# A change to a kernel

A Trainium2 kernel in Tile for eight cores. Each change is traced through the code before it is run; then its result is given, and at the end why.

## The inputs

From the reference program:

~~~python
D_MODEL = 1024
BATCH = 1
SEQ = 1024
DEPTH = 1
N_META = 16
ROPE_THETA = 10000.0
EPS = 1e-6
BLOCK_Q = 128
MLA_HEADS = 8
MLA_Q_RANK = 256
MLA_KV_RANK = 128
MLA_NOPE_DIM = 64
MLA_ROPE_DIM = 32
MLA_QK_DIM = MLA_NOPE_DIM + MLA_ROPE_DIM
MLA_V_DIM = 64
DSA_HEADS = 8
DSA_HEAD_DIM = 64
IDX_HEADS = 8
IDX_DIM = 64
TOPK_MAX = 256
MIX_WIDTH = MLA_HEADS * MLA_V_DIM + DSA_HEADS * DSA_HEAD_DIM
IN_SIZES = (MLA_Q_RANK, MLA_KV_RANK, MLA_ROPE_DIM,
            DSA_HEADS * DSA_HEAD_DIM, DSA_HEADS * DSA_HEAD_DIM, DSA_HEADS * DSA_HEAD_DIM,
            IDX_HEADS * IDX_DIM, IDX_DIM, IDX_HEADS)
C_IN = sum(IN_SIZES)
D_FF_RAW = -(-8 * D_MODEL // 3)
D_FF = -(-D_FF_RAW // 256) * 256
kernel_name = 'hybrid_mla_dsa_meta_layer'
_drawn_inputs = setup_float32
def setup_float32(seed: int = 0) -> dict:
    key = jax.random.key(0)
    ks = jax.random.split(key, 16)
    f32 = jnp.float32
    def w(k, shape, fan_in):
        return jax.random.normal(k, shape, f32) * (fan_in ** -0.5)
    def g(k, shape):
        return 1.0 + 0.02 * jax.random.normal(k, shape, f32)
    return {
        'x': jax.random.normal(ks[0], (BATCH, SEQ, D_MODEL), f32),
        'meta_tokens': jax.random.normal(ks[1], (N_META, D_MODEL), f32),
        'attn_norm_g': g(ks[2], (DEPTH, D_MODEL)),
        'w_in': w(ks[3], (DEPTH, D_MODEL, C_IN), D_MODEL),
        'mla_q_norm_g': g(ks[4], (DEPTH, MLA_Q_RANK)),
        'w_uq': w(ks[5], (DEPTH, MLA_Q_RANK, MLA_HEADS * MLA_QK_DIM), MLA_Q_RANK),
        'mla_kv_norm_g': g(ks[6], (DEPTH, MLA_KV_RANK)),
        'w_ukv': w(ks[7], (DEPTH, MLA_KV_RANK, MLA_HEADS * (MLA_NOPE_DIM + MLA_V_DIM)), MLA_KV_RANK),
        'w_o': w(ks[8], (DEPTH, MIX_WIDTH, D_MODEL), MIX_WIDTH),
        'ffn_norm_g': g(ks[9], (DEPTH, D_MODEL)),
        'w_gate': w(ks[10], (DEPTH, D_MODEL, D_FF), D_MODEL),
        'w_up': w(ks[11], (DEPTH, D_MODEL, D_FF), D_MODEL),
        'w_down': w(ks[12], (DEPTH, D_FF, D_MODEL), D_FF),
        'final_norm_g': g(ks[13], (D_MODEL,)),
    }
def setup_float32(seed=0):
    import zlib
    import numpy as np
    out = dict(_drawn_inputs(seed))
    spreads = {}
    factors = {'attn_norm_g': 5.028,
     'mla_q_norm_g': 8.0,
     'mla_kv_norm_g': 8.0,
     'ffn_norm_g': 3.887,
     'final_norm_g': 2.744}
    for name, (base, spread) in spreads.items():
        noise = np.random.default_rng([zlib.crc32(name.encode()), seed]).standard_normal(out[name].shape)
        drawn = base * np.exp(spread * noise) if base else spread * noise
        out[name] = __import__('jax').numpy.asarray(drawn.astype(out[name].dtype))
    for name, factor in factors.items():
        out[name] = (out[name] * factor).astype(out[name].dtype)
    return out
def setup_inputs():
    return {k: jnp.asarray(v).astype(jnp.bfloat16) for k, v in setup_float32(0).items()}
~~~

## The kernel

This version passes the check below. Parts that the changes do not touch are left out, as marked.

~~~python
import ml_dtypes
import numpy as np
import concourse.bass as bass
from concourse import mybir
F32 = mybir.dt.float32
BF16 = mybir.dt.bfloat16
F16 = mybir.dt.float16
I32 = mybir.dt.int32
ALU = mybir.AluOpType
AF = mybir.ActivationFunctionType
AX = mybir.AxisListType
NEG = -1.0e30
EPS = 1e-6
NCORE = 8
NROUND = 7
def input_shard_spec():
    return {}
def _tables():
    def cs(pos, half):
        inv = np.power(np.float32(10000.0), -np.arange(half, dtype=np.float32) / np.float32(half)).astype(np.float32)
        ang = (pos.astype(np.float32)[:, None] * inv[None, :]).astype(np.float32).astype(np.float64)
        return np.cos(ang), np.sin(ang)
    def rows(pos):
        c, s = cs(pos, 32)
        c16, s16 = cs(pos, 16)
        return np.concatenate([c, c, -s, s, c16, c16, -s16, s16], axis=1)
    main = np.zeros((NCORE, 128, 256), np.float32)
    for c in range(NCORE):
        main[c, :, :192] = rows(16 + 8 * np.arange(128) + c)
        main[c, :, 192] = c
# ... lines 31 to 38 stand in the diff
    V, S, G, T, SY = nc.vector, nc.scalar, nc.gpsimd, nc.tensor, nc.sync
    x = ins["x"]
    w_in = ins["w_in"][0].rearrange("(k p) c -> p k c", p=128)
    tabs = _tables()
    t_main = nc.inline_tensor(tabs[0], name="tmain")
    t_meta = nc.inline_tensor(tabs[1], name="tmeta")
    t_eyeb = nc.inline_tensor(np.eye(128).astype(ml_dtypes.bfloat16), name="teyeb")
    t_eyeh = nc.inline_tensor(np.eye(128).astype(np.float16), name="teyeh")
    pid = SY.partition_id()
    with (
        tc.sbuf_pool(name="cst", bufs=1) as cst,
        tc.sbuf_pool(name="wt", bufs=1) as wt,
        tc.sbuf_pool(name="wk", bufs=1) as wk,
        tc.sbuf_pool(name="wk2", bufs=2) as wk2,
# ... lines 53 to 59 stand in the diff
        def f4(shape, dt=F32):
            return pf4.tile(shape, dt, name="f4", tag="f4")
        def f2(shape, dt=F32):
            return pf2.tile(shape, dt, name="f2", tag="f2")
        def b2(shape, dt=F16):
            return pb2.tile(shape, dt, name="b2", tag="b2")
        def W(shape):
            return pw.tile(shape, BF16, name="W", tag="W")
        def big(dt=F32, n=1024):
            return psb.tile([128, n], dt, name="big", tag="big")
        def sm(dt=F32, n=512):
            return pss.tile([128, n], dt, name="sm", tag="sm")
        def ac(dt=F32, n=512):
            return pss.tile([128, n], dt, name="ac", tag="ac")
        SYNC = mybir.DependencyInfo(mybir.DependencyClass.Sync, mybir.DependencyReason.DATA)
        def gate(dma, after):
            tc.add_manual_dep(dma.ins, after.ins.name, SYNC, reason="queue order")
# ... lines 77 to 83 stand in the diff
        w_ki = wt.tile([128, 8, 72], BF16, name="w_ki")
        w_qi = W([128, 8, 512])
        gkv = cst.tile([128, 128], BF16, name="gkv")
        gq = cst.tile([128, 256], BF16, name="gq")
        w_kvr = wt.tile([128, 8, 160], BF16, name="w_kvr")
        w_cqq = W([128, 3584])
        w_cq = w_cqq[:, 0:2048].rearrange("p (k c) -> p k c", k=8)
        w_uq = w_cqq[:, 2048:3584].rearrange("p (k c) -> p k c", k=2)
        w_ukv = wt.tile([128, 1024], BF16, name="w_ukv")
        SY.dma_start(out=xb[:], in_=x.rearrange("o (i c) d -> (o c) i d", c=8)[bass.ds(pid, 1), :, :].rearrange("o i d -> (o i) d"))
        SY.dma_start(out=w_ki[:], in_=w_in[:, :, 2464:2536])
        S.dma_start(out=eyeb[:], in_=t_eyeb[:, :])
        S.dma_start(out=g8[:], in_=ins["attn_norm_g"][0].rearrange("(k p) -> k p", p=128))
        S.dma_start(out=xmb[:], in_=ins["meta_tokens"][:, :])
        warm = cst.tile([128, 1], F32, name="warm")
        mhalf = cst.tile([128, 1], F32, name="mhalf")
        V.memset(mhalf[:], -0.5)
        S.activation(out=warm[:], in_=mhalf[:], func=AF.Square)
        SY.dma_start(out=tm[:], in_=t_main[bass.ds(pid, 1), :, :].rearrange("o i d -> (o i) d"))
        S.dma_start(out=eyeh[:], in_=t_eyeh[:, :])
        S.dma_start(out=tmm[:], in_=t_meta[:, :])
        SY.dma_start(out=w_qi[:], in_=w_in[:, :, 1952:2464])
        SY.dma_start(out=w_kvr[:], in_=w_in[:, :, 256:416])
        S.dma_start(out=gkv[:], in_=ins["mla_kv_norm_g"][0:1, :].to_broadcast([128, 128]))
        S.dma_start(out=gq[:], in_=ins["mla_q_norm_g"][0:1, :].to_broadcast([128, 256]))
        SY.dma_start(out=w_cq, in_=w_in[:, :, 0:256])
        w_ks, w_vs, w_qs = W([128, 8, 512]), W([128, 8, 512]), W([128, 8, 512])
        w_o = [W([128, 4, 1024]) for _ in range(2)]
        gf = cst.tile([128, 1024], BF16, name="gf")
        gfin = cst.tile([128, 1024], BF16, name="gfin")
        junk = wk.tile([128, 1040], BF16, name="junk")
        junk2 = wk.tile([128, 1040], BF16, name="junk2")
        def rstd(dst, ss, n, np_=128):
            V.tensor_scalar(out=dst, in0=ss, scalar1=1.0 / n, scalar2=EPS, op0=ALU.mult, op1=ALU.add)
            G.tensor_tensor(out=dst, in0=dst, in1=mhalf[0:np_, :], op=ALU.pow)
        st = cst.tile([128, 64], F32, name="st")
# ... lines 120 to 134 stand in the diff
        ksM = cst.tile([128, 4, 16], F16, name="ksM")
        vsM = cst.tile([128, 512], BF16, name="vsM")
        kiL = wk.tile([128, 256], F16, name="kiL")
        kvL = wk.tile([128, 256], F16, name="kvL")
        krL = wk.tile([128, 128], F16, name="krL")
        ksL = wk.tile([128, 512], F16, name="ksL")
        vsL = wk.tile([128, 512], BF16, name="vsL")
        qiT = wk.tile([128, 8, 128], F16, name="qiT", tag="qi2")
        cqT = wk.tile([128, 2, 128], F16, name="cqT")
        qT = wk.tile([128, 4, 8, 32], F16, name="qT")
        qaT = wk.tile([128, 4, 8, 32], F16, name="qaT")
        qsT = wk.tile([128, 4, 4, 2, 32], F16, name="qsT")
        wukT = wk.tile([64, 8, 128], BF16, name="wukT", tag="wk2")
        score = wk.tile([128, 1040], F32, name="score")
# ... lines 149 to 155 stand in the diff
        ms.__enter__()
        def send(slot, dst, src, pat="R p f -> S p R f", **kw):
            cc.remote_dma_broadcast_einops(dst, src, remote_sem=cc.sems[slot], repeat=pat, **kw)
            trig = cc.last_trigger
            cc.wait_inc(cc.sems[slot], 16, acquire=[dst])
            return trig
# ... lines 162 to 167 stand in the diff
        tt = f4([128, 8, 128])
        pt = sm(BF16, 1024)
        for k in range(8):
            T.transpose(pt[:, k * 128:(k + 1) * 128], xb[:, k * 128:(k + 1) * 128], eyeb[:])
        ptv = pt[:].rearrange("p (k c) -> p k c", k=8)
        S.activation(out=junk[:, 0:1024], in_=xb[:], func=AF.Square, accum_out=st[:, 0:1])
        for hf in range(2):
            c = slice(hf * 4, hf * 4 + 4)
            V.tensor_tensor(out=tt[:, c], in0=ptv[:, c], in1=gT[:, c].unsqueeze(2).to_broadcast([128, 4, 128]), op=ALU.mult)
            S.copy(out=uh[:, c, 0:128], in_=tt[:, c])
        rstd(st[:, 1:2], st[:, 0:1], 1024)
        for hf in range(2):
            c = slice(hf * 4, hf * 4 + 4)
            V.tensor_tensor(out=ul[:, c, 0:128], in0=tt[:, c], in1=uh[:, c, 0:128], op=ALU.subtract)
        def scaled(src, r, n, lo):
            V.tensor_scalar(out=diag[0:n, 0:n], in0=eyeh[0:n, 0:n], scalar1=r, scalar2=None, op0=ALU.mult)
            pr = ac()
            T.matmul(pr[:, 0:n], lhsT=onesf[0:n, :], rhs=diag[0:n, 0:n], start=True, stop=True)
            V.tensor_tensor(out=uf[:, :, lo:lo + n], in0=src, in1=pr[:, 0:n].unsqueeze(1).to_broadcast([128, 8, n]), op=ALU.mult)
        def proj(ps, w, lo, hi, both=False, meta=False, ks=range(8)):
            m = slice(128, 144) if meta else slice(0, 128)
            us = [uh, ul] if both else [uf]
            for k in ks:
                for j, u in enumerate(us):
                    T.matmul(ps, lhsT=u[:, k, m], rhs=w[:, k, lo:hi], start=(k == 0 and j == 0), stop=(k == 7 and j == len(us) - 1))
        def rope(out, src, nh, d, r, np_=128, tab=None, off=0, eng=None, add=None):
            tab = tm if tab is None else tab
            eng = eng or V
# ... lines 196 to 204 left out
            def mul(o_, i_, t_):
                if r is None:
                    eng.tensor_tensor(out=o_, in0=i_, in1=t_, op=ALU.mult)
                else:
                    eng.scalar_tensor_tensor(out=o_, in0=i_, scalar=r, in1=t_, op0=ALU.mult, op1=ALU.mult)
# ... lines 210 to 213 left out
        def ki_rows(ps, np_, meta, tab):
            rr = (stm if meta else st)[0:np_, 1:2]
            r = wk2.tile([128, 64], F32, name="kir")
            rope(r[0:np_, :].unsqueeze(1), ps[0:np_, 0:64].unsqueeze(1), 1, 64, rr, np_, tab)
            d = wk2.tile([128, 4, 64], F16, name="kid")
            rb = r[0:np_, :].unsqueeze(1).to_broadcast([np_, 2, 64])
            V.tensor_copy(d[0:np_, 0:2, :], rb)
            V.tensor_tensor(out=d[0:np_, 2:4, :], in0=rb, in1=d[0:np_, 0:2, :], op=ALU.subtract)
            return d
        def ki_T(d, np_, dst):
            p2 = sm(F16, 1024)
            dv = d[0:np_].rearrange("p a b -> p (a b)")
            for j in range(2):
                T.transpose(p2[:, j * np_:(j + 1) * np_], dv[:, j * 128:(j + 1) * 128], eyeh[0:np_, 0:np_])
            S.copy(out=dst, in_=p2[:, 0:2 * np_])
        def kv_rows(ps, np_, meta, dr, tab, so=2):
            ss = (stm if meta else st)
            S.activation(out=junk[0:np_, 0:128], in_=ps[0:np_, 0:128], func=AF.Square, accum_out=ss[0:np_, so:so + 1])
            r = wk2.tile([128, 32], F16, name="krr")
            rope(r[0:np_, :].unsqueeze(1), ps[0:np_, 128:160].unsqueeze(1), 1, 32, None, np_, tab, 128)
            rstd(ss[0:np_, so + 1:so + 2], ss[0:np_, so:so + 1], 128, np_)
            V.scalar_tensor_tensor(out=dr[0:np_, :], in0=ps[0:np_, 0:128], scalar=ss[0:np_, so + 1:so + 2], in1=gkv[0:np_, :], op0=ALU.mult, op1=ALU.mult)
            return r
        def kv_T(r, np_, dt, dr):
            p2 = sm(F16, 1024)
            T.transpose(p2[:, 0:np_], dr[0:np_, :], eyeh[0:np_, 0:np_])
            T.transpose(p2[64:96, 128:128 + np_], r[0:np_, :], eyeh[0:np_, 0:np_])
            S.copy(out=dt[:, 0:np_], in_=p2[:, 0:np_])
            S.copy(out=dt[64:96, 128:128 + np_], in_=p2[64:96, 128:128 + np_])
        def qi_rows(pq):
            qr = f2([128, 4, 64])
            rope(qr[:], pq[:, 0:256].rearrange("p (n d) -> p n d", n=4), 4, 64, st[:, 1:2])
            qd = b2([128, 4, 128])
            S.copy(out=qd[:, :, 0:64], in_=qr[:])
            V.tensor_tensor(out=qd[:, :, 64:128], in0=qr[:], in1=qd[:, :, 0:64], op=ALU.subtract)
            return qd
        def qi_T(qd, hf):
            p2 = ac(F16, 1024)
# ... lines 252 to 285 stand in the diff
        G.memset(qT[96:128], 0.0)
        def KB(t, c0):
            return t[:, :, c0:c0 + 128].rearrange("p r (b j) -> p b r j", j=16)
        KIv = [KB(KI, 0), KB(KI, 128)]
        def idx_mm(h):
            pb = big()
            for half in range(2):
                for t in range(2):
                    T.matmul(pb[:, half * 512:(half + 1) * 512], lhsT=qiT[:, h, :], rhs=KIv[t][:, half * 4:half * 4 + 4], start=(t == 0), stop=(t == 1))
            return pb
        def idx_acc(h, pb):
            rl = f4([128, 1024])
            S.activation(out=rl[:], in_=pb[:], func=AF.Relu)
            if h == 0:
                V.tensor_scalar(out=score[:, 0:1024], in0=rl[:], scalar1=st[:, 8:9], scalar2=None, op0=ALU.mult)
            else:
# ... lines 302 to 416 stand in the diff
            row = []
            for g in range(4):
                n = 256 * (g + 1)
                t = wk.tile([128, n + 128], BF16, name=f"P{par}{g}")
                G.memset(t[:, n + 16:n + 128], 0.0)
                row.append(t)
            Pb.append(row)
        G.memset(qsT[:], 0.0)
        G.memset(vsM[:], 0.0)
        sm_t = cst.tile([128, 128], F32, name="smt")
        oT = wk.tile([128, 8, 128], BF16, name="oT", tag="qi2")
        oc = wk.tile([128, 8, 128], BF16, name="oc", tag="wk2")
        dmask = cst.tile([128, 1040], BF16, name="dmask")
        KVa, KVr = KB(KV, 0), KB(KV, 128)
        KSv = [KB(KS, 128 * a) for a in range(4)]
        def chunks(g):
            return [(0, 2 * g + 2)] if g < 2 else [(0, 4), (4, 2 * g + 2)]
        def mla_q(hg, g):
            return (t[:, g, 4 * hg:4 * hg + 4, :].rearrange("p h q -> p (h q)") for t in (qaT, qT))
        def mla_s(ps, hg, g):
# ... lines 437 to 453 left out
        def mla_o(t):
            hg, g = t["hg"], t["g"]
            p2 = sm(BF16, 1024)
# ... lines 457 to 477 left out
        def dsa_o(t):
            hg, g = t["hg"], t["g"]
            p2 = sm(BF16, 1024)
# ... lines 481 to 546 left out
        def topk_begin():
            V.tensor_reduce(out=A, in_=score[:], axis=AX.X, op=ALU.max, apply_absolute_value=True)
            V.tensor_scalar(out=A, in0=A, scalar1=1.0001, scalar2=1e-20, op0=ALU.mult, op1=ALU.add)
            V.tensor_scalar(out=st[:, 17:18], in0=A, scalar1=2.0, scalar2=None, op0=ALU.mult)
            V.tensor_scalar(out=stp[:], in0=tm[:, 200:232], scalar1=A, scalar2=None, op0=ALU.mult)
            V.scalar_tensor_tensor(out=score[:, 0:1024], in0=score[:, 0:1024], scalar=st[:, 17:18], in1=mask[:], op0=ALU.add, op1=ALU.add)
            V.tensor_scalar(out=score[:, 1024:1040], in0=score[:, 1024:1040], scalar1=st[:, 17:18], scalar2=None, op0=ALU.add)
            V.tensor_copy(tv[:, 0:1], A)
            topk_trials(0)
# ... lines 556 to 558 left out
        def topk_count(n):
            V.tensor_scalar(out=junk[:], in0=score[:], scalar1=tv[:, 1:2], scalar2=None, op0=ALU.is_ge, op1=ALU.add, accum_out=cn[:, 2 * n:2 * n + 1])
            S.activation(out=junk2[:], in_=score[:], func=AF.Sign, bias=tv[:, 2:3], accum_out=cn[:, 2 * n + 1:2 * n + 2])
        def topk_step(n):
            c1, c2 = cn[:, 2 * n:2 * n + 1], cn[:, 2 * n + 1:2 * n + 2]
            V.tensor_scalar(out=c1, in0=c1, scalar1=255.5, scalar2=None, op0=ALU.is_ge)
            V.tensor_scalar(out=c2, in0=c2, scalar1=511.0 - 1040.0, scalar2=c1, op0=ALU.is_ge, op1=ALU.add)
            V.scalar_tensor_tensor(out=tv[:, 0:1], in0=c2, scalar=stp[:, n:n + 1], in1=tv[:, 0:1], op0=ALU.mult, op1=ALU.add)
            if n + 1 < NROUND:
                topk_trials(n + 1)
            else:
                V.tensor_tensor(out=tv[:, 3:4], in0=tv[:, 0:1], in1=stp[:, n:n + 1], op=ALU.add)
                V.scalar_tensor_tensor(out=tv[:, 2:3], in0=stp[:, n:n + 1], scalar=-1.0, in1=tv[:, 0:1], op0=ALU.mult, op1=ALU.subtract)
        def topk_finish():
            S.activation(out=junk2[:], in_=score[:], func=AF.Sign, bias=tv[:, 2:3], accum_out=tv[:, 4:5])
            cand = pf4.tile([128, 1040], F32, name="f4", tag="f4")
            V.scalar_tensor_tensor(out=cand[:], in0=score[:], scalar=tv[:, 3:4], in1=score[:], op0=ALU.is_lt, op1=ALU.mult)
            v8 = cst.tile([128, 8], F32, name="v8")
            V.max(out=v8[:], in_=cand[:])
            V.tensor_scalar(out=tv[:, 5:6], in0=tv[:, 4:5], scalar1=-0.5, scalar2=256.0 - 520.0, op0=ALU.mult, op1=ALU.add)
            V.tensor_scalar(out=tv[:, 5:6], in0=tv[:, 5:6], scalar1=8.0, scalar2=0.5, op0=ALU.min, op1=ALU.add)
            o8 = cst.tile([128, 8], F32, name="o8")
            V.tensor_scalar(out=o8[:], in0=tm[:, 240:248], scalar1=tv[:, 5:6], scalar2=None, op0=ALU.is_le)
            V.scalar_tensor_tensor(out=o8[:, 0:7], in0=o8[:, 1:8], scalar=-1.0, in1=o8[:, 0:7], op0=ALU.mult, op1=ALU.add)
# ... lines 583 to 632 stand in the diff
            s_max(t)
            s_exp(t)
        for i in range(8):
# ... lines 636 to 654 stand in the diff
        s_O(tiles[7])
        po = ac()
        for a in range(4):
            for b in range(2):
                h = 2 * a + b
                T.matmul(po[64 * b:64 * b + 64, a * 128:(a + 1) * 128], lhsT=w_ukv[:, h * 128 + 64:h * 128 + 128], rhs=oc[:, h, :], start=True, stop=True)
        S.copy(out=oT[:, 0:4, :].rearrange("p a b -> p (a b)"), in_=po[:])
        h1 = f4([128, 1024])
        def out_proj(k0):
            ph = big()
            for half in range(2):
                for k in range(k0, k0 + 4):
                    T.matmul(ph[:, half * 512:half * 512 + 512], lhsT=oT[:, k, :], rhs=w_o[k // 4][:, k % 4, half * 512:half * 512 + 512], start=(k == k0), stop=(k == k0 + 3))
            V.tensor_tensor(out=h1[:], in0=ph[:], in1=xb[:] if k0 == 0 else h1[:], op=ALU.add)
        meta3(1)
# ... lines 670 to 686 left out
                out_proj(0)
        s_O(tiles[15])
        cc_cm.__exit__(None, None, None)
        def rows_T(rows, dst):
            p2 = sm(BF16, 1024)
            for k in range(8):
                T.transpose(p2[:, k * 128:(k + 1) * 128], rows[:, k * 128:(k + 1) * 128], eyeb[:])
            S.copy(out=dst[:].rearrange("p a b -> p (a b)"), in_=p2[:])
        out_proj(4)
        S.activation(out=junk[:, 0:1024], in_=h1[:], func=AF.Square, accum_out=st[:, 20:21])
        rstd(st[:, 21:22], st[:, 20:21], 1024)
        u2 = b2([128, 1024], BF16)
        V.scalar_tensor_tensor(out=u2[:], in0=h1[:], scalar=st[:, 21:22], in1=gf[:], op0=ALU.mult, op1=ALU.mult)
        u2T = b2([128, 8, 128], BF16)
        rows_T(u2, u2T)
# ... lines 702 to 708 stand in the diff
            wg = W([128, 8, 512])
            wu = W([128, 8, 512])
            wd = W([128, 4, 1024])
            SY.dma_start(out=wg[:, :, 0:nb * 128], in_=wg_d[:, :, b0 * 128:(b0 + nb) * 128])
            SY.dma_start(out=wu[:, :, 0:nb * 128], in_=wu_d[:, :, b0 * 128:(b0 + nb) * 128])
            SY.dma_start(out=wd[:, 0:nb, :], in_=wd_d[:, b0:b0 + nb, :])
            pg = sm()
            pu = ac()
            for b in range(nb):
                for ps_, w in ((pg, wg), (pu, wu)):
                    for k in range(8):
                        T.matmul(ps_[:, b * 128:(b + 1) * 128], lhsT=w[:, k, b * 128:(b + 1) * 128], rhs=u2T[:, k, :], start=(k == 0), stop=(k == 7))
            sg = f2([128, 512])
            S.activation(out=sg[:, 0:nb * 128], in_=pg[:, 0:nb * 128], func=AF.Silu)
            V.tensor_tensor(out=mT[:, b0:b0 + nb, :].rearrange("p a b -> p (a b)"), in0=pu[:, 0:nb * 128], in1=sg[:, 0:nb * 128], op=ALU.mult)
            for b in range(nb):
                for half in range(2):
                    T.matmul(ph2[:, half * 512:half * 512 + 512], lhsT=mT[:, b0 + b, :], rhs=wd[:, b, half * 512:half * 512 + 512], start=(b0 + b == 0), stop=(b0 + b == 21))
        V.tensor_tensor(out=h1[:], in0=ph2[:], in1=h1[:], op=ALU.add)
        S.activation(out=junk[:, 0:1024], in_=h1[:], func=AF.Square, accum_out=st[:, 22:23])
        rstd(st[:, 23:24], st[:, 22:23], 1024)
        yo = b2([128, 1024], BF16)
        V.scalar_tensor_tensor(out=yo[:], in0=h1[:], scalar=st[:, 23:24], in1=gfin[:], op0=ALU.mult, op1=ALU.mult)
        every = [W([128, 8, 512]) for _ in range(2)]
        ms.__exit__(None, None, None)
        with tc.collective(replica_groups=groups, shared_outs=[e[:] for e in every], sems=2) as c2:
            for i, e in enumerate(every):
                c2.remote_dma_broadcast_einops(e[:], yo[:, i * 512:i * 512 + 512], remote_sem=c2.sems[i], repeat="R p f -> S p R f")
            for i, e in enumerate(every):
                c2.wait_inc(c2.sems[i], 16, acquire=[e[:]])
                SY.dma_start(out=outs[0][0].rearrange("(i r) d -> i r d", r=8)[:, :, i * 512:i * 512 + 512], in_=e[:])
~~~

## The check

Each version is built for the chip and then run in the instruction-level simulator with its race detector on. The run must end, and the outputs must be finite and agree with the reference within bounds. A version can fail by a data race, a semaphore race, a deadlock, NaN or inf, wrong values, a read of memory that it has not written, or a refusal by the build. The simulator fills memory that was never written with NaN and refuses most reads of bytes that still belong to an earlier tile. Tile gives a tile its slot at its first write; tiles of one tag take their slots in the order in which the code first writes them, while other ready work may be reordered; a deadlock over slots is found when the kernel is built.

## Change 1, to the kernel above

~~~diff
--- before.py
+++ after.py
@@ -31,8 +31,9 @@
         main[c, :, 240:248] = np.arange(1, 9)
         for n in range(32):
             main[c, :, 200 + n] = 2.0 / 3.0 ** (n + 1)
-    meta = np.zeros((16, 256), np.float32)
-    meta[:, :192] = rows(np.arange(16))
+    meta = np.zeros((128, 256), np.float32)
+    for q in range(4):
+        meta[32 * q:32 * q + 16, :192] = rows(np.arange(16))
     return main, meta
 def kernel(tc, ins, outs):
     nc = tc.nc
@@ -53,7 +54,7 @@
         tc.sbuf_pool(name="pf4", bufs=3) as pf4,
         tc.sbuf_pool(name="pf2", bufs=6) as pf2,
         tc.sbuf_pool(name="pb2", bufs=4) as pb2,
-        tc.sbuf_pool(name="pw", bufs=9) as pw,
+        tc.sbuf_pool(name="pw", bufs=11) as pw,
         tc.psum_pool(name="psb", bufs=2) as psb,
         tc.psum_pool(name="pss", bufs=2) as pss,
     ):
@@ -77,7 +78,7 @@
         xb = cst.tile([128, 1024], BF16, name="xb")
         xmb = f2([16, 1024], BF16)
         tm = cst.tile([128, 256], F32, name="tm")
-        tmm = cst.tile([16, 256], F32, name="tmm")
+        tmm = cst.tile([128, 256], F32, name="tmm")
         eyeb = cst.tile([128, 128], BF16, name="eyeb")
         eyeh = cst.tile([128, 128], F16, name="eyeh")
         g8 = cst.tile([8, 128], BF16, name="g8")
@@ -120,15 +121,15 @@
         stm = cst.tile([16, 16], F32, name="stm")
         uh = wk.tile([128, 8, 144], BF16, name="uh")
         ul = wk.tile([128, 8, 144], BF16, name="ul")
-        uf = wk.tile([128, 8, 144], F16, name="uf")
+        uf = wk.tile([128, 8, 160], F16, name="uf")
         onesf = cst.tile([128, 128], F32, name="onesf")
         diag = cst.tile([128, 128], F32, name="diag")
         gT = cst.tile([128, 8], F32, name="gT")
-        KI = cst.tile([128, 8, 256], F16, name="KI")
-        KV = cst.tile([128, 8, 256], F16, name="KV")
+        KIV = pw.tile([128, 2, 8, 256], F16, name="KIV", tag="W")
+        KI, KV = KIV[:, 0], KIV[:, 1]
         KR = cst.tile([128, 8, 128], F16, name="KR")
-        KS = cst.tile([128, 8, 512], F16, name="KS", tag="KS8")
-        VS = cst.tile([128, 8, 512], BF16, name="VS")
+        KS = pw.tile([128, 8, 512], F16, name="KS", tag="W")
+        VS = W([128, 8, 512])
         kiM = cst.tile([128, 2, 16], F16, name="kiM")
         kvM = cst.tile([128, 256], F16, name="kvM")
         krM = cst.tile([128, 128], F16, name="krM")
@@ -149,7 +150,7 @@
         mask = cst.tile([128, 1024], BF16, name="mask")
         sel = cst.tile([128, 4, 4, 32], BF16, name="sel")
         groups = [list(range(8))]
-        cc_cm = tc.collective(replica_groups=groups, shared_outs=[KI[:], KV[:], KR[:], KS[:], VS[:]], sems=5)
+        cc_cm = tc.collective(replica_groups=groups, shared_outs=[KIV[:], KR[:], KS[:], VS[:]], sems=5)
         cc = cc_cm.__enter__()
         ET = mybir.EngineType
         ms = tc.manual_schedule(engines={ET.PE})
@@ -162,6 +163,7 @@
         SHUF = "R (b j) f -> S (R j) b f"
         G.memset(onesf[:], 1.0)
         G.memset(kvL[:], 0.0)
+        G.memset(uf[:, :, 144:160], 0.0)
         pg = ac(BF16, 1024)
         T.transpose(pg[:, 0:8], g8[:], eyeb[0:8, 0:8])
         V.tensor_copy(gT[:], pg[:, 0:8])
@@ -252,34 +254,39 @@
             for h in range(4):
                 T.transpose(p2[:, h * 128:(h + 1) * 128], qd[:, h, :], eyeh[:])
             S.copy(out=qiT[:, hf * 4:hf * 4 + 4, :].rearrange("p a b -> p (a b)"), in_=p2[:, 0:512])
+        pmt = ac(BF16, 1024)
+        for k in range(8):
+            T.transpose(pmt[:, k * 16:(k + 1) * 16], xmb[:, k * 128:(k + 1) * 128], eyeb[0:16, 0:16])
         pki = sm()
         proj(pki[:, 0:72], w_ki, 0, 72, both=True)
         kd = ki_rows(pki, 128, False, tm)
+        junkm = f2([16, 1024], BF16)
+        S.activation(out=junkm[:], in_=xmb[:], func=AF.Square, accum_out=stm[:, 0:1])
+        rstd(stm[:, 1:2], stm[:, 0:1], 1024, 16)
+        tmt = f2([128, 8, 16])
+        V.tensor_tensor(out=tmt[:], in0=pmt[:, 0:128].rearrange("p (k c) -> p k c", k=8), in1=gT[:].unsqueeze(2).to_broadcast([128, 8, 16]), op=ALU.mult)
+        V.tensor_copy(uh[:, :, 128:144], tmt[:])
+        V.tensor_tensor(out=ul[:, :, 128:144], in0=tmt[:], in1=uh[:, :, 128:144], op=ALU.subtract)
         pq0 = ac()
         proj(pq0[:, 0:256], w_qi, 0, 256, both=True, ks=range(4))
         ki_T(kd, 128, kiL[:])
         V.tensor_scalar(out=st[:, 8:16], in0=pki[:, 64:72], scalar1=(8 ** -0.5) * 0.125, scalar2=st[:, 1:2], op0=ALU.mult, op1=ALU.mult)
-        s_ki = send(0, KI[:], kiL[:])
+        s_ki = send(0, KI, kiL[:])
         gate(SY.dma_start(out=w_ks[:], in_=w_in[:, :, 928:1440]), s_ki)
+        gate(SY.dma_start(out=w_ukv[:], in_=ins["w_ukv"][0]), s_ki)
         gate(SY.dma_start(out=w_uq, in_=ins["w_uq"][0].rearrange("(k p) c -> p k c", p=128)), s_ki)
-        gate(SY.dma_start(out=w_ukv[:], in_=ins["w_ukv"][0]), s_ki)
+        gate(SY.dma_start(out=w_vs[:], in_=w_in[:, :, 1440:1952]), s_ki)
         G.memset(kvM[:], 0.0)
         G.memset(krM[:], 0.0)
         proj(pq0[:, 0:256], w_qi, 0, 256, both=True, ks=range(4, 8))
+        qd0 = qi_rows(pq0)
+        pq1 = sm()
+        proj(pq1[:, 0:256], w_qi, 256, 512, both=True, ks=range(4))
         scaled(tt[:], st[:, 1:2], 128, 0)
-        qd0 = qi_rows(pq0)
-        pkv = sm()
-        proj(pkv[:, 0:160], w_kvr, 0, 160)
-        krr = kv_rows(pkv, 128, False, krL, tm)
-        pq1 = ac()
-        proj(pq1[:, 0:256], w_qi, 256, 512, both=True)
+        scaled(tmt[:], stm[:, 1:2], 16, 128)
+        proj(pq1[:, 0:256], w_qi, 256, 512, both=True, ks=range(4, 8))
+        qd1 = qi_rows(pq1)
         qi_T(qd0, 0)
-        kv_T(krr, 128, kvL, krL)
-        send(1, KV[:], kvL[:])
-        s_kr = send(2, KR[:], krL[:], SHUF, sizes={"b": 8})
-        gate(SY.dma_start(out=w_vs[:], in_=w_in[:, :, 1440:1952]), s_kr)
-        gate(SY.dma_start(out=w_qs[:], in_=w_in[:, :, 416:928]), s_kr)
-        qd1 = qi_rows(pq1)
         dio = f4([128, 8, 8, 16], I32)
         G.iota(dio[:], pattern=[[128, 8], [1, 8], [8, 16]], base=0, channel_multiplier=-8)
         G.tensor_scalar(out=mask[:], in0=dio[:].rearrange("p a b c -> p (a b c)"), scalar1=tm[:, 192:193], scalar2=NEG, op0=ALU.is_gt, op1=ALU.mult)
@@ -302,115 +309,92 @@
                 V.scalar_tensor_tensor(out=score[:, 0:1024], in0=rl[:], scalar=st[:, 8 + h:9 + h], in1=score[:, 0:1024], op0=ALU.mult, op1=ALU.add)
         X = {}
         def f0_pe():
-            pm = ac(BF16, 1024)
-            for k in range(8):
-                T.transpose(pm[:, k * 16:(k + 1) * 16], xmb[:, k * 128:(k + 1) * 128], eyeb[0:16, 0:16])
-            X["pm"] = pm
-            X["pc"] = sm()
-            proj(X["pc"][:, 0:256], w_cq, 0, 256)
-        def f0_post():
-            pmv = X["pm"][:, 0:128].rearrange("p (k c) -> p k c", k=8)
-            S.activation(out=junk[:, 0:256], in_=X["pc"][:, 0:256], func=AF.Square, accum_out=st[:, 4:5])
-            junkm = f2([16, 1024], BF16)
-            S.activation(out=junkm[:], in_=xmb[:], func=AF.Square, accum_out=stm[:, 0:1])
-            X["tm"] = f2([128, 8, 16])
-            V.tensor_tensor(out=X["tm"][:], in0=pmv, in1=gT[:].unsqueeze(2).to_broadcast([128, 8, 16]), op=ALU.mult)
-            V.tensor_copy(uh[:, :, 128:144], X["tm"][:])
-            V.tensor_tensor(out=ul[:, :, 128:144], in0=X["tm"][:], in1=uh[:, :, 128:144], op=ALU.subtract)
-            rstd(st[:, 5:6], st[:, 4:5], 256)
-            rstd(stm[:, 1:2], stm[:, 0:1], 1024, 16)
-        def f1_pe():
+            X["pkv"] = sm()
+            proj(X["pkv"][:, 0:160], w_kvr, 0, 160)
+            X["krr"] = kv_rows(X["pkv"], 128, False, krL, tm)
             X["pki"] = ac()
             proj(X["pki"][0:16, 0:72], w_ki, 0, 72, both=True, meta=True)
-            X["pks"] = sm()
-            proj(X["pks"][:], w_ks, 0, 512)
-        def f1_post():
+            X["kdm"] = ki_rows(X["pki"], 16, True, tmm)
+        def f1_pe():
+            qi_T(qd1, 1)
+            pc = sm()
+            proj(pc[:, 0:256], w_cq, 0, 256)
+            S.activation(out=junk[:, 0:256], in_=pc[:, 0:256], func=AF.Square, accum_out=st[:, 4:5])
+            rstd(st[:, 5:6], st[:, 4:5], 256)
             X["cqn"] = wk.tile([128, 256], F16, name="cqn")
-            V.scalar_tensor_tensor(out=X["cqn"][:], in0=X["pc"][:, 0:256], scalar=st[:, 5:6], in1=gq[:], op0=ALU.mult, op1=ALU.mult)
-            X["kdm"] = ki_rows(X["pki"], 16, True, tmm)
+            V.scalar_tensor_tensor(out=X["cqn"][:], in0=pc[:, 0:256], scalar=st[:, 5:6], in1=gq[:], op0=ALU.mult, op1=ALU.mult)
+        def f2_pe():
+            kv_T(X["krr"], 128, kvL, krL)
+            send(1, KV, kvL[:])
+            s_kr = send(2, KR[:], krL[:], SHUF, sizes={"b": 8})
+            gate(SY.dma_start(out=w_qs[:], in_=w_in[:, :, 416:928]), s_kr)
+            pks = sm()
+            proj(pks[:], w_ks, 0, 512)
             X["ksr"] = f2([128, 512])
-            S.copy(out=X["ksr"][:], in_=X["pks"][:])
-        def f2_pe():
+            S.copy(out=X["ksr"][:], in_=pks[:])
+            X["ksq"] = b2([128, 8, 64])
+            rope(X["ksq"][:], X["ksr"][:].rearrange("p (n d) -> p n d", n=8), 8, 64, None, eng=G)
+        def f3_pe():
             p2 = sm(F16, 1024)
             for k in range(2):
                 T.transpose(p2[:, k * 128:(k + 1) * 128], X["cqn"][:, k * 128:(k + 1) * 128], eyeh[:])
-            X["pcq"] = p2
-            scaled(X["tm"][:], stm[:, 1:2], 16, 128)
+            S.copy(out=cqT[:].rearrange("p a b -> p (a b)"), in_=p2[:, 0:256])
             p2 = ac(BF16, 1024)
             for h in range(8):
                 T.transpose(p2[:, h * 128:(h + 1) * 128], w_ukv[:, h * 128:(h + 1) * 128], eyeb[:])
-            X["puk"] = p2
-        def f2_post():
-            S.copy(out=cqT[:].rearrange("p a b -> p (a b)"), in_=X["pcq"][:, 0:256])
-            S.copy(out=wukT[:].rearrange("p a b -> p (a b)"), in_=X["puk"][0:64, :])
-            X["ksq"] = b2([128, 8, 64])
-            rope(X["ksq"][:], X["ksr"][:].rearrange("p (n d) -> p n d", n=8), 8, 64, None, eng=G)
-        def f3_pe():
-            X["pu"] = (sm(), ac())
-            for ps, lo, hi in ((X["pu"][0], 0, 480), (X["pu"][1], 480, 768)):
+            S.copy(out=wukT[:].rearrange("p a b -> p (a b)"), in_=p2[0:64, :])
+            ki_T(X["kdm"], 16, kiM[:].rearrange("p a b -> p (a b)"))
+        def f4_pe():
+            X["qm"] = wk.tile([128, 8, 96], F16, name="qm")
+            for mk, h0, h1 in ((sm, 0, 5), (ac, 5, 8)):
+                ps = mk()
                 for k in range(2):
-                    T.matmul(ps[:, 0:hi - lo], lhsT=cqT[:, k, :], rhs=w_uq[:, k, lo:hi], start=(k == 0), stop=(k == 1))
-        def f3_post():
-            X["qm"] = wk.tile([128, 8, 96], F16, name="qm")
-            for ps, h0, h1 in ((X["pu"][0], 0, 5), (X["pu"][1], 5, 8)):
+                    T.matmul(ps[:, 0:96 * (h1 - h0)], lhsT=cqT[:, k, :], rhs=w_uq[:, k, 96 * h0:96 * h1], start=(k == 0), stop=(k == 1))
                 v = ps[:, 0:96 * (h1 - h0)].rearrange("p (n d) -> p n d", n=h1 - h0)
                 S.copy(out=X["qm"][:, h0:h1, 0:64], in_=v[:, :, 0:64])
                 rope(X["qm"][:, h0:h1, 64:96], v[:, :, 64:96], h1 - h0, 32, None, 128, tm, 128)
-        def f4_pe():
             X["pkv"] = sm()
             proj(X["pkv"][0:16, 0:160], w_kvr, 0, 160, meta=True)
-            p2 = ac(F16, 1024)
-            for h in range(8):
-                T.transpose(p2[0:96, h * 128:(h + 1) * 128], X["qm"][:, h, :], eyeh[:])
-            X["pqm"] = p2
-        def f4_post():
-            S.mul(out=qT[0:96], in_=X["pqm"][0:96, :].rearrange("p (h g q) -> p g h q", h=8, g=4), mul=96 ** -0.5)
             X["krm"] = kv_rows(X["pkv"], 16, True, krM, tmm)
         def f5_pe():
-            X["pa"] = big()
-            for h in range(8):
-                T.matmul(X["pa"][:, h * 128:(h + 1) * 128], lhsT=wukT[:, h, :], rhs=qT[0:64, :, h, :], start=True, stop=True)
             p2 = sm(F16, 1024)
             rv = X["ksq"][:].rearrange("p (a b) d -> p a (b d)", a=4)
             for a in range(4):
                 T.transpose(p2[:, a * 128:(a + 1) * 128], rv[:, a, :], eyeh[:])
-            X["pks2"] = p2
-        def f5_post():
-            S.copy(out=qaT[:], in_=X["pa"][:].rearrange("p (h g q) -> p g h q", h=8, g=4))
-            S.copy(out=ksL[:], in_=X["pks2"][:, 0:512])
+            S.copy(out=ksL[:], in_=p2[:, 0:512])
             send(3, KS[:], ksL[:])
-        def f6_pe():
-            ki_T(X["kdm"], 16, kiM[:].rearrange("p a b -> p (a b)"))
-            X["pvs"] = ac()
-            proj(X["pvs"][:], w_vs, 0, 512)
-        def f6_post():
-            S.copy(out=vsL[:], in_=X["pvs"][:])
+            pvs = sm()
+            proj(pvs[:], w_vs, 0, 512)
+            S.copy(out=vsL[:], in_=pvs[:])
             s_vs = send(4, VS[:], vsL[:], SHUF, sizes={"b": 8})
             for i in range(2):
                 gate(SY.dma_start(out=w_o[i][:], in_=ins["w_o"][0].rearrange("(k p) c -> p k c", p=128)[:, 4 * i:4 * i + 4, :]), s_vs)
             gate(SY.dma_start(out=gf[:], in_=ins["ffn_norm_g"][0:1, :].to_broadcast([128, 1024])), s_vs)
             gate(SY.dma_start(out=gfin[:], in_=ins["final_norm_g"].rearrange("(o d) -> o d", o=1).to_broadcast([128, 1024])), s_vs)
-        def f7_pe():
+        def f6_pe():
+            p2 = ac(F16, 1024)
+            for h in range(8):
+                T.transpose(p2[0:96, h * 128:(h + 1) * 128], X["qm"][:, h, :], eyeh[:])
+            S.mul(out=qT[0:96], in_=p2[0:96, :].rearrange("p (h g q) -> p g h q", h=8, g=4), mul=96 ** -0.5)
+            kv_T(X["krm"], 16, kvM, krM)
             pm = sm()
             for h in range(8):
                 for t in range(2):
                     T.matmul(pm[:, h * 16:(h + 1) * 16], lhsT=qiT[:, h, :], rhs=kiM[:, t, :], start=(t == 0), stop=(t == 1))
-            X["pim"] = pm
-            kv_T(X["krm"], 16, kvM, krM)
-        def f7_post():
             rm = wk.tile([128, 8, 16], F32, name="rm")
-            S.activation(out=rm[:].rearrange("p a b -> p (a b)"), in_=X["pim"][:, 0:128], func=AF.Relu)
+            S.activation(out=rm[:].rearrange("p a b -> p (a b)"), in_=pm[:, 0:128], func=AF.Relu)
             V.tensor_tensor(out=rm[:], in0=rm[:], in1=st[:, 8:16].unsqueeze(2).to_broadcast([128, 8, 16]), op=ALU.mult)
             V.tensor_reduce(out=score[:, 1024:1040], in_=rm[:].rearrange("p a b -> p b a"), axis=AX.X, op=ALU.add)
+        def f7_pe():
+            pa = big()
+            for h in range(8):
+                T.matmul(pa[:, h * 128:(h + 1) * 128], lhsT=wukT[:, h, :], rhs=qT[0:64, :, h, :], start=True, stop=True)
+            S.copy(out=qaT[:], in_=pa[:].rearrange("p (h g q) -> p g h q", h=8, g=4))
         fpe = [f0_pe, f1_pe, f2_pe, f3_pe, f4_pe, f5_pe, f6_pe, f7_pe]
-        fpo = [f0_post, f1_post, f2_post, f3_post, f4_post, f5_post, f6_post, f7_post]
         for h in range(8):
-            if h == 2:
-                qi_T(qd1, 1)
-            pb = idx_mm(h)
-            idx_acc(h, pb)
+            with tc.high_priority():
+                idx_acc(h, idx_mm(h))
             fpe[h]()
-            fpo[h]()
         G.tensor_copy(sel[:], eyeb[:].rearrange("p (g q) -> p g q", g=4).unsqueeze(2).to_broadcast([128, 4, 4, 32]))
         Pb = []
         for par in range(2):
@@ -583,50 +567,45 @@
             V.scalar_tensor_tensor(out=o8[:], in0=o8[:], scalar=1.0, in1=v8[:], op0=ALU.mult, op1=ALU.mult, accum_out=tv[:, 6:7])
             V.tensor_scalar(out=tv[:, 6:7], in0=tv[:, 6:7], scalar1=-1.0e29, scalar2=None, op0=ALU.max)
             V.tensor_scalar(out=dmask[:], in0=score[:], scalar1=tv[:, 6:7], scalar2=NEG, op0=ALU.is_lt, op1=ALU.mult)
+        def meta_cols(w):
+            ps = sm()
+            for k in range(8):
+                for q in range(4):
+                    T.matmul(ps[32 * q:32 * q + 32, 0:128], lhsT=uf[:, k, 128:160], rhs=w[:, k, 128 * q:128 * q + 128], start=(k == 0), stop=(k == 7), tile_position=(0, 32 * q))
+            return ps
         def d0():
-            X["pqs"] = sm()
-            proj(X["pqs"][:], w_qs, 0, 512)
-        def d0b():
-            X["qsr"] = f2([128, 512])
-            S.copy(out=X["qsr"][:], in_=X["pqs"][:])
+            pqs = sm()
+            proj(pqs[:], w_qs, 0, 512)
+            qsr = f2([128, 512])
+            S.copy(out=qsr[:], in_=pqs[:])
             X["qsq"] = b2([128, 8, 64])
-            rope(X["qsq"][:], X["qsr"][:].rearrange("p (n d) -> p n d", n=8), 8, 64, None, eng=G)
+            rope(X["qsq"][:], qsr[:].rearrange("p (n d) -> p n d", n=8), 8, 64, None, eng=G)
         def d1():
-            X["pksm"] = sm()
-            proj(X["pksm"][0:16, :], w_ks, 0, 512, meta=True)
-        def d1b():
-            X["ksmr"] = f2([16, 512])
-            S.copy(out=X["ksmr"][:], in_=X["pksm"][0:16, :])
-            X["ksmq"] = b2([16, 8, 64])
-            rope(X["ksmq"][:], X["ksmr"][:].rearrange("p (n d) -> p n d", n=8), 8, 64, None, 16, tmm, eng=G)
+            ps = meta_cols(w_ks)
+            X["ksmr"] = f2([128, 128])
+            X["ksmq"] = wk2.tile([128, 2, 64], F16, name="ksmq")
+            S.copy(out=X["ksmr"][:], in_=ps[:, 0:128])
+            rope(X["ksmq"][:], X["ksmr"][:].rearrange("p (n d) -> p n d", n=2), 2, 64, None, 128, tmm, eng=G)
+            ps = meta_cols(w_vs)
+            for q in range(4):
+                S.copy(out=vsM[0:16, 128 * q:128 * q + 128], in_=ps[32 * q:32 * q + 16, 0:128])
         def d2():
             p2 = sm(F16, 1024)
             qv = X["qsq"][:].rearrange("p (a b) d -> p a (b d)", a=4)
             for a in range(4):
                 T.transpose(p2[:, a * 128:(a + 1) * 128], qv[:, a, :], eyeh[:])
-            X["pqT"] = p2
-        def d2b():
-            pv = X["pqT"][:, 0:512].rearrange("p (a g q) -> p g a q", a=4, g=4)
+            pv = p2[:, 0:512].rearrange("p (a g q) -> p g a q", a=4, g=4)
             S.mul(out=qsT[0:64, :, :, 0, :], in_=pv[0:64], mul=0.125)
             S.mul(out=qsT[64:128, :, :, 1, :], in_=pv[64:128], mul=0.125)
         def d3():
-            X["pvm"] = sm()
-            proj(X["pvm"][0:16, :], w_vs, 0, 512, meta=True)
-        def d3b():
-            S.copy(out=vsM[0:16, :], in_=X["pvm"][0:16, :])
-        def d4():
             p2 = sm(F16, 1024)
-            rv = X["ksmq"][:].rearrange("p (a b) d -> p a (b d)", a=4)
-            for a in range(4):
-                T.transpose(p2[:, a * 16:(a + 1) * 16], rv[:, a, :], eyeh[0:16, 0:16])
-            X["pkT"] = p2
-        def d4b():
-            S.copy(out=ksM[:].rearrange("p a b -> p (a b)"), in_=X["pkT"][:, 0:64])
+            T.transpose(p2[:, 0:128], X["ksmq"][:].rearrange("p a b -> p (a b)"), eyeh[:])
+            S.copy(out=ksM[:], in_=p2[:, 0:128].rearrange("p (a x) -> p a x", x=32)[:, :, 0:16])
         none = lambda: None
-        dpe = [d0, d1, none, d3, d2, d4, none, none]
-        dpo = [d0b, d1b, none, d3b, d2b, d4b, none, none]
-        topk_begin()
-        topk_count(0)
+        dpe = [d0, d1, none, d2, d3, none, none, none]
+        with tc.high_priority():
+            topk_begin()
+            topk_count(0)
         meta3(0)
         for t in tiles[0:2]:
             s_S(t)
@@ -636,19 +615,19 @@
             t = tiles[i]
             s_T(t)
             s_sum(t)
-            if i < 7:
-                topk_step(i)
-                if i < 6:
-                    topk_count(i + 1)
-                else:
-                    topk_finish()
+            with tc.high_priority():
+                if i < 7:
+                    topk_step(i)
+                    if i < 6:
+                        topk_count(i + 1)
+                    else:
+                        topk_finish()
             if i:
                 s_O(tiles[i - 1])
             if i + 2 < 8:
                 s_S(tiles[i + 2])
             dpe[i]()
             s_PV(t)
-            dpo[i]()
             if i + 2 < 8:
                 s_max(tiles[i + 2])
                 s_exp(tiles[i + 2])
@@ -702,7 +681,7 @@
         wg_d = ins["w_gate"][0].rearrange("(k p) c -> p k c", p=128)
         wu_d = ins["w_up"][0].rearrange("(k p) c -> p k c", p=128)
         wd_d = ins["w_down"][0].rearrange("(k p) c -> p k c", p=128)
-        mT = cst.tile([128, 22, 128], BF16, name="mT", tag="KS8")
+        mT = cst.tile([128, 22, 128], BF16, name="mT")
         groups_ff = [(0, 4), (4, 4), (8, 4), (12, 4), (16, 4), (20, 2)]
         ph2 = big()
         for b0, nb in groups_ff:
~~~

### Trace

1. Hunks in order.
- `meta` becomes 128 rows, with the 16 table rows at 32q; `tmm` becomes [128, 256].
- `pw` goes from 9 to 11 slots of tag W. `KIV`, `KS` and `VS` move there, with `KI`, `KV` as halves of `KIV`. `mT` gets its own `cst` space.
- `uf` widens to 160 columns, with a memset of 144:160.
- The meta-token block (`pmt`, `junkm`, `tmt`) moves ahead of the index loop. `pq1` moves to tag sm and is split in two. Both `scaled` calls move.
- `w_ukv` and `w_vs` move in the gated DMA list.
- `f0..f7` fold posts into PE parts and are regrouped; index work is under `tc.high_priority()`.
- `meta_cols` computes meta K and V in four column tiles. `d0..d3` replace eight functions.
- Top-k runs at high priority.

2. Space. `cst` loses KI 4096, KV 4096, KS/mT 8192 and VS 8192 = 24576 bytes per partition. Added: two slots × 8192 = 16384, `mT` 22·128·2 = 5632, `uf` 8·16·2 = 256, `ksmq` 2 × 256 = 512, together 22784. `tmm` keeps 1024 bytes per partition, since a 16-row tile reserves its bytes on all partitions. The net change is −1792, so the total shrinks.

3. Do tag-W tiles deadlock? `KIV` is 2·8·256·2 = 8192 bytes and `KS`, `VS` are 8192, so slots do not grow. Held together: `w_qi`, `w_cqq`, `KIV`, `KS`, `VS`, `w_ks`, `w_vs`, `w_qs`, two `w_o`: 10 of 11. None waits, whether the shared outputs take slots at `cc_cm.__enter__()` or at their sends. The first `wg` is the eleventh; `wu` and `wd` take slots whose readers (`w_qi` in the index projections, `w_cqq` in f4) precede them. The 18 FFN tiles and `every` then recycle slots whose readers precede them in code. No cycle.

4. Are slots of remotely written tiles reused too early? A core reads `KIV`, `KS` or `VS` only after `cc.wait_inc(cc.sems[slot], 16, acquire=[dst])`, so all peers' bytes have landed before the last reader and hence before the release. `every` remains guarded by its own `tc.collective`.

5. Does a half of a tile serve as a destination? `KI, KV = KIV[:, 0], KIV[:, 1]` are [128, 8, 256] views, the shape the sends had, inside the declared `KIV[:]`. `KB(KI, 0)` slices 128 columns and steps 256 per core: contents unchanged. Bytes 0:4096 and 4096:8192 are disjoint, so send 1 into KV may land while index matmuls read KI. Whether the collective insists on whole tiles is not visible; the Trainium skill does not say.

6. Meta block producers. `pmt` takes eight [16,128] transposes into columns 16k:16k+16, even runs. `tmt` reads `pmt[:, 0:128]` and `gT`, both written. `uh`, `ul` columns 128:144 are written before f0 runs `proj(..., meta=True)`. `stm[:, 1:2]` comes from `rstd` before `ki_rows` and `scaled(tmt[:], stm[:, 1:2], 16, 128)`. `uf` 0:128 and 128:144 are both filled before f0's `w_kvr` projection and f4's meta one.

7. PSUM slots before the loop, two per tag, with PE in code order. ac: `pg`, `pmt`, `pq0`, `pr`, `pr`, qi_T's `p2`. `pq0` needs `pg` freed by the `gT` copy. The first `pr` needs `pmt` freed by the `tmt` multiply. The second needs `pq0` freed by `qi_rows(pq0)`, whose last matmul precedes it. sm: `pt`, `pki`, ki_T's `p2`, `pq1`: `pt` is freed by `tt` and `pki` by `ki_rows` and `st[:, 8:16]`. None of these readers needs a later matmul.

8. Does interrupting `pq1` spoil its sum? k = 0..3 go to its sm bank with start at k=0, then two `pr` matmuls go to ac banks, then k = 4..7 without start. A start clears bits only in its own bank and quadrants, as the PSUM page of the Trainium skill has it; the tags have different banks. The sum stands.

9. Index loop by hand. h=0: `idx_mm(0)` uses qiT head 0 from `qi_T(qd0, 0)`; f0 fills `pkv`, `krr`, `pki`, `kdm`. h=1: f1 runs `qi_T(qd1, 1)`, ahead of `idx_mm(4)`, then `cqn`. h=2: f2 sends KV and KR and makes `ksq`. h=3: f3 reads `cqn`, `w_ukv`, `kdm` and writes `cqT`, `wukT`, `kiM`. h=4: f4 uses `cqT`, `w_uq` and writes `qm`, `krm`. h=5: f5 transposes `ksq`, sends KS and VS. h=6: f6 reads `qm`, `kiM`, `krm`. h=7: f7 reads `wukT`, `qT`. Every name precedes its reader.

10. Could a cross-core wait form a cycle? `idx_mm(0)` waits for KI from all cores, and each core's send 0 comes before it with only earlier PE work. KV, KR, KS and VS are sent during f2 and f5, consumed only after the loop. `w_ks`, `w_ukv`, `w_uq`, `w_vs` gate on `s_ki`, `w_qs` on `s_kr`, `w_o` on `s_vs`: each gate names an earlier trigger.

11. Loop slots. f4 takes sm, ac, sm, each read at once by ScalarE or VectorE. `pa` is a big tile after `idx_mm(7)` and waits for `pb` of h=6, freed by Relu. Tag b2 holds `qd0`, `qd1`, `ksq`, `qsq`: four of four, and `u2` comes long after. For f2, `xmb` now dies early. The temporaries of `rope` stand in left-out lines.

12. `meta_cols`: lhsT is `uf[:, k, 128:160]` (M=32), output partitions 32q..32q+31, `tile_position=(0, 32 * q)`. The TensorE page of the Trainium skill wants the column position to match the output's start partition and the row to match the operands': 0 and 32q do. Four groups interleave in one bank: k=0 starts q=0..3, then k=1. Would q=1's start clear q=0's bits? The zero region is bank × quadrants written, and each group owns one quadrant with M=32 exactly. The four are column tiles of one row tile, so they may share a bank.

13. Are rows 16..31 of each quadrant defined? `G.memset(uf[:, :, 144:160], 0.0)` gives zeros, and `tmm` rows there are zeros by `np.zeros((128, 256))`. So `S.copy(out=X["ksmr"][:], in_=ps[:, 0:128])` and the 128-row rope are finite. GpSimd works on SBUF only here.

14. Layout of `ksM`. Partition 32q+m holds columns 128q..128q+127, heads 2q and 2q+1, for meta token m. The transpose puts it at `p2[:, 32q+m]`; x=32 and `0:16` give `ksM[:, q, m]`, the old order a=q. For `vsM`, rows 32q..32q+15 go to partitions 0..15, columns 128q on: all 512 columns for q = 0..3. Starts are multiples of 32, 16 partitions each; partitions 16+ stay zero by `G.memset(vsM[:], 0.0)`, earlier in code.

15. Main loop. i=0 d0 makes `qsq`; i=1 d1; i=3 d2 writes `qsT`; i=4 d3 writes `ksM`. All precede `meta3(1)`. Dropping the `dpo` calls removes no wait, since each PSUM read moved into its function. `high_priority` changes order only among ready work; score, `tv`, `junk` keep tracked dependencies.

16. Weighing. No certain fault appears. Residual doubt: `KIV` halves as collective destinations and slot pressure in unseen helpers. The riskiest new access is the four-quadrant accumulation in `meta_cols`, closed by `ps[32 * q:32 * q + 32, 0:128]` with a 32-column lhsT zeroed past 144. The forecast is a pass.

Verdict before the run: it passes the check (chance of passing: 77 in 100).

### Result

The version passed the check.

## Why change 1 passed

A near version read memory that it had not written, or went out of bounds:

~~~text
concourse.bass_interp.WorkerFailure: Worker process crashed during simulation: 1 (exit code 1), 2 (exit code 1), 3 (exit code 1), 4 (exit code 1), 5 (exit code 1), 7 (exit code 1)
Worker 1 raised RuntimeError: Attempt to read data for psum tensor sm_806 (id: 49) accessed memory that's potentially conflicting with
- sm_780 (line 72, id: 46)
(The other workers' errors are in this exception's `raised`, and on stderr.)
~~~

From that version to this one:

~~~diff
--- before.py
+++ after.py
@@ -122,5 +122,5 @@
         uh = wk.tile([128, 8, 144], BF16, name="uh")
         ul = wk.tile([128, 8, 144], BF16, name="ul")
-        uf = wk.tile([128, 8, 144], F16, name="uf")
+        uf = wk.tile([128, 8, 160], F16, name="uf")
         onesf = cst.tile([128, 128], F32, name="onesf")
         diag = cst.tile([128, 128], F32, name="diag")
@@ -164,4 +164,5 @@
         G.memset(onesf[:], 1.0)
         G.memset(kvL[:], 0.0)
+        G.memset(uf[:, :, 144:160], 0.0)
         pg = ac(BF16, 1024)
         T.transpose(pg[:, 0:8], g8[:], eyeb[0:8, 0:8])
@@ -571,5 +572,5 @@
             for k in range(8):
                 for q in range(4):
-                    T.matmul(ps[32 * q:32 * q + 16, 0:128], lhsT=uf[:, k, 128:144], rhs=w[:, k, 128 * q:128 * q + 128], start=(k == 0), stop=(k == 7), tile_position=(0, 32 * q))
+                    T.matmul(ps[32 * q:32 * q + 32, 0:128], lhsT=uf[:, k, 128:160], rhs=w[:, k, 128 * q:128 * q + 128], start=(k == 0), stop=(k == 7), tile_position=(0, 32 * q))
             return ps
         def d0():
~~~

The place most likely to break is `meta_cols`. Its tile `ps` is read whole by `S.copy(out=X["ksmr"][:], in_=ps[:, 0:128])`, 128 partitions, while the meta tokens fill only 16 rows of each quadrant.

In the near version `lhsT=uf[:, k, 128:144]` wrote `ps[32 * q:32 * q + 16, 0:128]`. Over q = 0..3 that is 64 of 128 partitions. Rows 32q+16 to 32q+31 still belonged to the slot's earlier tile. The message fits: a read of `sm_806` touched memory potentially conflicting with `sm_780`. It names neither the instruction nor the rows. The copy into `ksmr` is the read, since the two versions differ only in `uf` and `meta_cols`, and the only other readers of `ps`, the `vsM` copies, take just the written `ps[32 * q:32 * q + 16, 0:128]`.

The passing version uses `uf[:, k, 128:160]` and `ps[32 * q:32 * q + 32, 0:128]`, so all 128 partitions are written. `G.memset(uf[:, :, 144:160], 0.0)` makes the 16 added columns defined zeros; leaving it out is not run.

The deciding rule, that most reads of bytes that still belong to an earlier tile are refused, this copy's among them, comes from the task's check and the message. The PSUM page adds that `first_mm` clears per bank and quadrant, so the four groups with M=32, one quadrant each, can share a bank.

The old kernel read its meta projections only where written: `X["pksm"][0:16, :]` and `X["pvm"][0:16, :]`.

On a chip. No chip run of this version is shown, and a pass in the simulator leaves that open.

The trace in hindsight. The forecast was right. Step 13 decided it: it asked whether rows 16..31 of each quadrant are defined and closed this with the memset; step 12 gave the 32-row output.

Step 1 is false: "`d0..d3` replace eight functions". The diff removes ten (d0 to d4, d0b to d4b). Nothing depended on it.

The other counts hold: 24576 against 22784 bytes, ten tag-W tiles held, 18 FFN tiles.

Step 5 left open whether views of `KIV` serve as collective destinations; the run accepts them. Step 11 left `rope` temporaries unseen; no deadlock was found. Step 15 rests on `meta3`, whose body is left out.

To carry over. When a change packs short row blocks into 32-row quadrants of one PSUM tile and then reads the tile whole, compare the partitions the matmuls write with those each reader takes, and check that any padding columns of the operand are written first.
